# Two-layer modulated mixer with Fourier, pooling and attention branches

A Trainium2 kernel in Tile, and a series of changes to it. Each change is traced through the code, then its result is given.

Each layer normalises and modulates 128-token tiles into F32R high and low parts `H`, then projects them chunk by chunk on the tensor engine, with three accumulating matmuls per product (high-high and the two cross terms) in one-bank PSUM tiles of tag `x`. The chunks feed a Fourier mixer, a pooling mixer and an attention stage, whose gated results go through an output projection. Modulation and gate sums run in large part on the vector engine, in generators such as `gate_rows`, which `next` advances between projections. Weights and tables arrive by DMA from the SP and ACT queues. Most large SBUF tiles share tag `t5` (28 slots) and most small ones tag `e2` (9 slots), and the framework derives all semaphores and slot releases from the accesses to each tile.

## The inputs

The reference program's inputs, by name, type and shape:

~~~text
x: float32 [1, 1024, 1024]
c: float32 [1, 1024]
ctx: float32 [1, 256, 1024]
c_ctx: float32 [1024]
norm_g: float32 [2, 1024]
w_mod: float32 [2, 1024, 3072]
b_mod: float32 [2, 3072]
w_in: float32 [2, 1024, 3072]
w_fourier: float32 [2, 4, 64, 64]
w_pool: float32 [2, 4, 64, 64]
pool_scale: float32 [2, 256]
qk_norm_g: float32 [2, 2, 64]
lam_vecs: float32 [2, 4, 64]
subln_g: float32 [2, 128]
w_out: float32 [2, 1024, 1024]
~~~

## The kernel

This version passes the check below. Parts that the changes do not touch are left out, as marked.

~~~python
import math
import numpy as np
import concourse.bass as bass
import concourse.bacc as bacc
import concourse.tile as tile
from concourse import mybir
from concourse.bass_utils import run_bass_kernel_spmd
F32 = mybir.dt.float32
F32R = mybir.dt.float32r
AF = mybir.ActivationFunctionType
ALU = mybir.AluOpType
AX = mybir.AxisListType
PSUM = bass.MemoryType.PSUM
DRAM = bass.MemoryType.DRAM
D = 1024
SEQ = 1024
CTX = 256
NTOK = SEQ + CTX
KT = D // 128
NH = 4
EPS = 1e-6
MULT, ADD, SUB = ALU.mult, ALU.add, ALU.subtract
GATE_F, IN_A, GATE_P, IN_B, GATE_T0, GATE_T1, IN_K0, IN_K1, IN_Q0, IN_Q1, IN_V0, IN_V1 = range(12)
CHUNK_COL = [2048, 0, 2304, 256, 2560, 2816, 1024, 1280, 512, 768, 1536, 1792]
def build(tc, I, out):
    nc = tc.nc
    pe, act, dve, pool, sp = nc.tensor, nc.scalar, nc.vector, nc.gpsimd, nc.sync
    cpool = tc.alloc_tile_pool(name="const", bufs=1)
    big = tc.alloc_tile_pool(name="big", bufs=28)
    wp = tc.alloc_tile_pool(name="w", bufs=2)
    e2p = tc.alloc_tile_pool(name="e2", bufs=9)
    smp = tc.alloc_tile_pool(name="sm", bufs=12)
    PSP = {}
    drp = tc.alloc_tile_pool(name="dr", bufs=1, space=DRAM)
    cnt = [0]
    def nm(s):
        cnt[0] += 1
        return f"{s}_{cnt[0]}"
    def T5(shape, dt=F32):
        return big.tile(shape, dt, tag="t5", name=nm("t5"))
    def E2(shape=(128, 512), dt=F32):
        return e2p.tile(list(shape), dt, tag="e2", name=nm("e2"))
    def SM(n=1, dt=F32):
        return smp.tile([128, n], dt, tag=f"sm{n}", name=nm("sm"), bufs={1: 16, 4: 14}.get(n, 4))
    def ps_phase(which):
        if PSP:
            PSP["pool"].release()
        PSP["pool"] = tc.alloc_tile_pool(name=nm("ps"), bufs=8 if which == "A" else 2, space=PSUM, reuse_waits="tile")
    def PS(dt=F32):
        return PSP["pool"].tile([128, 1536], dt, tag="S", name=nm("S"))
    def PX(dt=F32, n=512):
        return PSP["pool"].tile([128, n], dt, tag="x", name=nm("x"))
    def C(shape, name, dt=F32):
        return cpool.tile(shape, dt, name=name)
    def const(name, shape, key=None):
        t = C(shape, name)
        act.dma_start(t, I[key or name])
        return t
    cT = C([128, KT, 2], "cT")
    sp.dma_start(cT, I["cT"])
    ones = C([128, 128], "ones")
    dve.memset(ones, 1.0)
    mhalf = C([128, 8], "mhalf")
    dve.memset(mhalf, -0.5)
    sc = C([128, KT, 2], "sc")
    th = SM(16)
    act.activation(th[:, 0:1], ones[:, 0:1], AF.Tanh)
    act.activation(th, cT.rearrange("p k t -> p (k t)"), AF.Tanh, scale=0.5)
    dve.scalar_tensor_tensor(sc.rearrange("p k t -> p (k t)"), th, 1.0, cT.rearrange("p k t -> p (k t)"), ADD, MULT)
    dve.tensor_scalar(sc, sc, 0.5, None, MULT)
    ident = const("ident", [128, 128])
    ngT = const("ngT", [128, 2, KT])
    bmodT = const("bmodT", [128, 2, 16])
    poolw = const("poolw", [128, 2])
    pooledge = const("pooledge", [128, 2, 16])
    pscT = const("pscT", [128, 2, 2])
    identR = C([128, 128], "identR", F32R)
    shiftT = [C([128, KT, 2], f"shiftT{l}") for l in range(2)]
    scaleT = [C([128, KT, 2], f"scaleT{l}") for l in range(2)]
    lamneg = [C([128, 1], f"lamneg{l}") for l in range(2)]
    sublnR = [C([128, 128], f"subln{l}") for l in range(2)]
    xpart = [drp.tile([10, 128, D], F32, name=f"xpart{l}") for l in range(2)]
    x1 = drp.tile([10, 128, D], F32, name="x1")
    qd = [drp.tile([10, 128, 512], F32, name=f"qd{l}") for l in range(2)]
    r1 = C([128, 10], "r1")
    gsd = [drp.tile([10, 128, 512], F32, name=f"gsd{l}") for l in range(2)]
    growd = [[drp.tile([128, D], F32, name=f"growd{l}_{t}") for t in range(2)] for l in range(2)]
    def lam_setup(l):
        lam_init = 0.8 - 0.6 * math.exp(-0.3 * l)
        lv = E2([128, 4, 64])
        act.dma_start(lv.rearrange("p a b -> p (a b)"), I["lam"][l:l + 1].partition_broadcast(128)[:, 0, :])
        pr = E2([128, 2, 64])
        dve.tensor_tensor(pr, lv[:, 0:4:2, :], lv[:, 1:4:2, :], MULT)
        s2 = SM(2)
        dve.tensor_reduce(s2, pr, AX.X, ADD)
        act.activation(s2, s2, AF.Exp)
        t = SM(1)
        dve.tensor_tensor(t, s2[:, 1:2], s2[:, 0:1], SUB)
        dve.tensor_scalar(lamneg[l], t, -lam_init, None, ADD)
        sg = E2([128, 128])
        act.dma_start(sg, I["subln"][l:l + 1].partition_broadcast(128)[:, 0, :])
        dve.tensor_scalar(sublnR[l], sg, 0.5 * (1.0 - lam_init), None, MULT)
    def mod_finish(l, k, sh, scl):
        n = sh.shape[1]
        def cols(t, o):
            return t[:, l, o + k:o + k + n].unsqueeze(2).to_broadcast([128, n, 2])
        dve.tensor_tensor(shiftT[l][:, k:k + n, :], sh, cols(bmodT, 0), ADD)
        t = SM(16)
        tv = t.rearrange("p (k t) -> p k t", t=2)[:, 0:n, :]
        dve.tensor_tensor(tv, scl, cols(bmodT, 8), ADD)
        dve.tensor_scalar(tv, tv, 1.0, None, ADD)
        dve.tensor_tensor(scaleT[l][:, k:k + n, :], tv, cols(ngT, 0), MULT)
    def mod0_load(q):
        ws = []
        for kp in range(KT // 2):
            w = T5([128, 2, 512])
            sp.dma_start(w, I["wmS"][q, 2 * kp:2 * kp + 2].rearrange("k p c -> p k c"))
            ws.append(w)
        return ws
    def mod0_mm(ws, half_way=None):
        ps = PX()
        for k in range(KT):
            if k == KT // 2 and half_way:
                half_way()
            pe.matmul(ps[0:2, :], lhsT=sc[:, k, :], rhs=ws[k // 2][:, k % 2, :], start=(k == 0), stop=(k == KT - 1))
        return ps
    def mod0_fin(q, pm):
        row = E2()
        dve.tensor_copy(row[0:2, :], pm[0:2, :])
        ps = PX()
        psv = ps[:, 0:8].rearrange("p (i c t) -> p i c t", i=2, c=2)
        for i in range(4):
            pe.transpose(ps[:, 2 * i:2 * i + 2], row[0:2, i * 128:i * 128 + 128], ident[0:2, 0:2])
        mod_finish(0, 2 * q, psv[:, 0], psv[:, 1])
    def mod0_acc(ws, acc):
        for k in range(KT):
            for i in range(2):
                w = ws[k // 2][:, k % 2, i * 256:i * 256 + 256]
                for t in range(2):
                    a, sk = acc[:, 2 * i + t, :], sc[:, k, t:t + 1]
                    if k == 0:
                        dve.tensor_scalar(a, w, sk, None, MULT)
                    else:
                        dve.scalar_tensor_tensor(a, w, sk, a, MULT, ADD)
            yield
    def mod0_sum(q, acc):
        ps = PX()
        psv = ps[:, 0:8].rearrange("p (i c t) -> p i c t", i=2, c=2)
        for i in range(2):
            for ct in range(2):
                for t in range(2):
                    pe.matmul(psv[:, i, ct, t:t + 1], lhsT=acc[:, 2 * i + t, ct * 128:ct * 128 + 128],
                              rhs=ones[:, 0:1], start=True, stop=True)
        mod_finish(0, 2 * q, psv[:, 0], psv[:, 1])
    def mod_acc(src, c0, sides, res, eng2=None):
        acc = T5([128, 2, 512])
        res.append(acc)
        ws = []
        def load(kp):
            w = T5([128, 2, 512])
            act.dma_start(w, src[2 * kp:2 * kp + 2, :, c0:c0 + 512].rearrange("k p c -> p k c"))
            ws.append(w)
        load(0)
        load(1)
        yield
        for k in range(KT):
            for s in sides:
                a, w, sk = acc[:, s, :], ws[k // 2][:, k % 2, :], sc[:, k, s:s + 1]
                if k == 0:
                    dve.tensor_scalar(a, w, sk, None, MULT)
                else:
                    dve.scalar_tensor_tensor(a, w, sk, a, MULT, ADD)
            if k % 2 and k // 2 + 2 < KT // 2:
                load(k // 2 + 2)
            yield
    def gate_rows(l, src, c0, sides):
        for hf in range(2):
            accs = []
            yield from mod_acc(src, c0 + hf * 512, sides, accs)
            for s in sides:
                bm = E2()
                sp.dma_start(bm, I["bmodg"][l:l + 1, hf * 512:hf * 512 + 512].partition_broadcast(128)[:, 0, :])
                yield
                yield
                ps = PX()
                pe.matmul(ps, lhsT=ones, rhs=accs[0][:, s, :], start=True, stop=True)
                dve.tensor_tensor(bm, ps, bm, ADD)
                sp.dma_start(growd[l][s][:, hf * 512:hf * 512 + 512], bm)
    def mod1():
        m1 = C([128, 2, KT, 2], "m1")
        m1v = m1.rearrange("p a k t -> p (a k) t")
        def total(q, acc):
            for s in range(2):
                ps = PX()
                for ct in range(4):
                    pe.transpose(ps[:, ct * 128:ct * 128 + 128], acc[:, s, ct * 128:ct * 128 + 128], ident)
                dve.tensor_reduce(m1v[:, 4 * q:4 * q + 4, s], ps.rearrange("p (c e) -> p c e", c=4), AX.X, ADD)
        last = None
        for q in range(4):
            accs = []
            for n, _ in enumerate(mod_acc(I["wmB"], q * 512, (0, 1), accs)):
                if n == 4 and last is not None:
                    total(q - 1, last)
                yield
            last = accs[0]
        for _ in range(3):
            yield
        total(3, last)
        mod_finish(1, 0, m1[:, 0], m1[:, 1])
    def x_load(src, j):
        x = T5([128, D])
        sp.dma_start(x, src[j])
        return x
    def x_rms(x, r):
        ss = SM(2)
        for hf in range(2):
            if hf:
                yield
            sq = E2()
            act.activation(sq, x[:, hf * 512:hf * 512 + 512], AF.Square, accum_out=ss[:, hf:hf + 1])
        pool.tensor_tensor(r, ss[:, 0:1], ss[:, 1:2], ADD)
        pool.tensor_scalar(r, r, 1.0 / D, EPS, MULT, ADD)
        pool.tensor_tensor(r, r, mhalf[:, 0:1], ALU.pow)
    GROUPS = {0: (0, 1, 2, 3), 1: (4, 5, 6, 7), 2: (8, 9)}
    def h_block(l, k, g, xn, H, on_act=False):
        tiles = GROUPS[g]
        s = 1 if g == 2 else 0
        n = 128 * len(tiles)
        c0 = tiles[0] * 128
        ps = PX()
        for i, j in enumerate(tiles):
            pe.transpose(ps[:, i * 128:i * 128 + 128], xn[j][:, k * 128:k * 128 + 128], ident)
        hf = E2()
        sc1, sh1 = scaleT[l][:, k, s:s + 1], shiftT[l][:, k, s:s + 1]
        if on_act:
            act.activation(hf[:, :n], ps[:, :n], AF.Identity, scale=sc1, bias=sh1)
        else:
            dve.tensor_scalar(hf[:, :n], ps[:, :n], sc1, sh1, MULT, ADD)
        act.activation(H[k][0][:, c0:c0 + n], hf[:, :n], AF.Copy)
        eng = dve if g == 2 else pool
        eng.tensor_tensor(H[k][1][:, c0:c0 + n], hf[:, :n], H[k][0][:, c0:c0 + n].bitcast(F32), SUB)
    wsrc = []
    for l in range(2):
# ... lines 244 to 248 left out
    def w_dma():
        if wsrc:
            src, a, b = wsrc.pop(0)
            sts = []
            for hf in range(2):
                st = wp.tile([128, a // 2, b], F32, tag="st", name=nm("st"), bufs=2)
                sp.dma_start(st, src[:, hf * (a // 2):(hf + 1) * (a // 2), :])
                sts.append(st)
            wst.append((sts, a, b))
    def w_pieces(lo_eng):
        sts, a, b = wst.pop(0)
        hi = wp.tile([128, a, b], F32R, tag="wh", name=nm("wh"))
        lo = wp.tile([128, a, b], F32R, tag="wl", name=nm("wl"))
        wready.append((hi, lo))
        for hf, st in enumerate(sts):
            sl = slice(hf * (a // 2), (hf + 1) * (a // 2))
            act.activation(hi[:, sl, :], st, AF.Copy)
            lo_eng[hf].tensor_tensor(lo[:, sl, :], st, hi[:, sl, :].bitcast(F32), SUB)
            yield
    def w_split(lo_eng=(dve, pool)):
        if wst:
            for _ in w_pieces(lo_eng):
                pass
    def w_get(*lo_eng):
        w_split(*lo_eng)
        w_dma()
        return wready.pop(0)
    def cols(ntok):
        return [(c0, min(512, ntok - c0)) for c0 in range(0, ntok, 512)]
    def proj_T_k(ps, H, W, ct, ntok, k, only=None):
        n = 3 * k
        for wi, hi in ((0, 0), (0, 1), (1, 0)):
            for p, (c0, m) in zip(ps, cols(ntok)):
                if only is None or c0 // 512 in only:
                    pe.matmul(p[:, :m], lhsT=W[wi][:, k, ct * 128:ct * 128 + 128],
                              rhs=H[k][hi][:, c0:c0 + m], start=(n == 0), stop=(n == 3 * KT - 1))
            n += 1
    def proj_T(H, W, ct, ntok, *parts):
        ps = [PX() for _ in cols(ntok)]
        for part in parts or (None,):
            for k in range(KT):
                proj_T_k(ps, H, W, ct, ntok, k, part)
        return ps
    def proj_tok(H, W, npair, post):
        for p in range(npair):
            bank = PX()
            for i in range(2):
                j = 2 * p + i
                n = 0
                for k in range(KT):
                    for hi, wi in ((0, 0), (0, 1), (1, 0)):
                        pe.matmul(bank[:, i * 256:i * 256 + 256], lhsT=H[k][hi][:, j * 128:j * 128 + 128],
                                  rhs=W[wi][:, k, :], start=(n == 0), stop=(n == 3 * KT - 1))
                        n += 1
            post(p, bank)
    def fourier_tabs(l):
        tabs = [E2([128, 4, 128]) for _ in range(5)]
        for i in range(4):
            sp.dma_start(tabs[i], I["dft"][:, i])
        sp.dma_start(tabs[4], I["dftc"])
        return tabs
    def fourier_load(l, ct):
        cs = E2([128, 4, 128])
        sp.dma_start(cs[:, 0:2, :], I["cd"])
        sp.dma_start(cs[:, 2, :], I["wfb"][l, ct])
        return cs
# ... lines 315 to 328 left out
    def fourier_fft(A, ntok):
        RT = math.sqrt(0.5)
        F = T5([128, 10, 128])
# ... lines 332 to 344 left out
        dve.scalar_tensor_tensor(F[:, 6, :], e[:, 2, :], -RT, d[:, 0, :], MULT, ADD)
        dve.scalar_tensor_tensor(F[:, 3, :], e[:, 3, :], -RT, d[:, 2, :], MULT, SUB)
        dve.scalar_tensor_tensor(F[:, 7, :], e[:, 3, :], -RT, d[:, 2, :], MULT, ADD)
        if ntok > SEQ:
            dve.tensor_tensor(F[:, 8, :], A[:, 1024:1152], A[:, 1152:1280], ADD)
            dve.tensor_tensor(F[:, 9, :], A[:, 1024:1152], A[:, 1152:1280], SUB)
        n = ntok // 128
        hi, lo = [T5([128, 10, 128], F32R) for _ in range(2)]
        act.activation(hi[:, :n, :], F[:, :n, :], AF.Copy)
        pool.tensor_tensor(lo[:, :n, :], F[:, :n, :], hi[:, :n, :].bitcast(F32), SUB)
        return hi, lo
    def fourier_chan(F, M, ntok):
        U = [T5([128, 4, 256]) for _ in range(2)]
        def pair(z0, m0, z1, m1):
            ps = PX()
            for i, z, m in ((0, z0, m0), (1, z1, m1)):
                for n, (f, w) in enumerate(((0, 0), (0, 1), (1, 0))):
                    pe.matmul(ps[:, i * 256:i * 256 + 256], lhsT=F[f][:, z, :], rhs=M[w][:, m, :], start=(n == 0), stop=(n == 2))
            return ps[:, 0:256], ps[:, 256:512]
        a, b = pair(0, 0, 1, 0)
        act.activation(U[0][:, 0, :], a, AF.Copy)
        act.activation(U[1][:, 0, :], b, AF.Copy)
        for k in (1, 2, 3):
            a, b = pair(2 * k, 0, 2 * k + 1, 1)
            c = E2([128, 256])
            act.activation(c, b, AF.Copy)
            hi, lo = U[0][:, k, :], U[1][:, 4 - k, :]
            if k == 2:
                hi, lo = lo, hi
            dve.tensor_tensor(hi, a, c, ADD)
            dve.tensor_tensor(lo, a, c, SUB)
        if ntok > SEQ:
            V = T5([128, 2, 256])
            a, b = pair(8, 0, 9, 0)
            act.activation(V[:, 0, :], a, AF.Copy)
            act.activation(V[:, 1, :], b, AF.Copy)
            U.append(V)
        return U
    def fourier_tok(Us, tabs, gs, ntok):
        zf = T5([128, NTOK])
        def part2(half, U):
            py = PX()
            for i in range(4 if half < 2 else 2):
                if half < 2:
                    co, si = tabs[half][:, i, :], tabs[2 + half][:, i, :]
                else:
                    co, si = tabs[4][:, i, :], tabs[4][:, 2 + i, :]
                pe.matmul(py[:, i * 128:i * 128 + 128], lhsT=U[:, i, 0:128], rhs=co, start=True, stop=False)
                pe.matmul(py[:, i * 128:i * 128 + 128], lhsT=U[:, i, 128:256], rhs=si, start=False, stop=True)
            if half < 2:
                def v(t):
                    return t[:, 0:SEQ].rearrange("p (b a) -> p a b", a=8)[:, half * 4:half * 4 + 4, :]
                yv = py.rearrange("p (a b) -> p a b", a=4)
            else:
                def v(t):
                    return t[:, SEQ:NTOK].rearrange("p (b a) -> p a b", a=2)
                yv = py[:, 0:256].rearrange("p (a b) -> p a b", a=2)
            dve.tensor_tensor(v(zf), yv, v(gs), MULT)
        for half, U in enumerate(Us):
            part2(half, U)
        hi = T5([128, NTOK], F32R)
        lo = T5([128, NTOK], F32R)
        act.activation(hi[:, :ntok], zf[:, :ntok], AF.Copy)
        pool.tensor_tensor(lo[:, :ntok], zf[:, :ntok], hi[:, :ntok].bitcast(F32), SUB)
        return hi, lo
    def pooling(l, ct, wpb, gs, b, ntok):
        psc = pscT[:, l, ct:ct + 1]
        zs = []
        for c0, L in ((0, SEQ), (SEQ, CTX)):
            if c0 >= ntok:
                continue
            Lp = L + 16
            new = T5 if c0 == 0 else E2
            u = new([128, Lp])
            dve.memset(u[:, 0:8], 0.0)
            dve.memset(u[:, 8 + L:Lp], 0.0)
            for q0 in range(0, L, 512):
                m = min(512, L - q0)
                ps = PX()
                pe.matmul(ps[:, :m], lhsT=wpb, rhs=b[:, c0 + q0:c0 + q0 + m], start=True, stop=True)
                act.activation(u[:, 8 + q0:8 + q0 + m], ps[:, :m], AF.Copy, scale=psc)
            s2 = new([128, Lp])
            s4 = new([128, Lp])
            dve.tensor_tensor(s2[:, 1:Lp], u[:, 0:Lp - 1], u[:, 1:Lp], ADD)
            if ct == 0:
                pool.tensor_tensor(s4[64:128, 2:Lp - 1], s2[64:128, 1:Lp - 2], s2[64:128, 3:Lp], ADD)
            else:
                dve.tensor_tensor(s4[:, 2:Lp - 1], s2[:, 1:Lp - 2], s2[:, 3:Lp], ADD)
                dve.tensor_tensor(s2[:, 4:Lp - 3], s4[:, 2:Lp - 5], s4[:, 6:Lp - 1], ADD)
                dve.tensor_tensor(s4[64:128, 8:Lp - 8], s2[64:128, 4:Lp - 12], s2[64:128, 12:Lp - 4], ADD)
            for part, t in ((slice(0, 64), s2), (slice(64, 128), s4)):
                ed = SM(16)
                for e0, o in ((8, 0), (L, 8)):
                    dve.tensor_tensor(ed[part, o:o + 8], t[part, e0:e0 + 8], pooledge[part, ct, o:o + 8], MULT)
                    dve.tensor_tensor(ed[part, o:o + 8], ed[part, o:o + 8], u[part, e0:e0 + 8], SUB)
                dve.scalar_tensor_tensor(u[part, 8:8 + L], t[part, 8:8 + L], poolw[part, ct:ct + 1],
                                         u[part, 8:8 + L], MULT, SUB)
                for e0, o in ((8, 0), (L, 8)):
                    dve.tensor_copy(u[part, e0:e0 + 8], ed[part, o:o + 8])
            dve.tensor_tensor(u[:, 8:8 + L], u[:, 8:8 + L], gs[:, c0:c0 + L], MULT)
            zs.append((u, c0, L))
        hi = T5([128, NTOK], F32R)
        lo = T5([128, NTOK], F32R)
        for u, c0, L in zs:
            act.activation(hi[:, c0:c0 + L], u[:, 8:8 + L], AF.Copy)
            (dve if ct else pool).tensor_tensor(lo[:, c0:c0 + L], u[:, 8:8 + L], hi[:, c0:c0 + L].bitcast(F32), SUB)
        return hi, lo
    def layer(l, src, dst, carry):
        full = l == 0
        ntokA = NTOK if full else SEQ
        npA = ntokA // 256
        nA = ntokA // 128
        def gate_post(ps):
            t = T5([128, NTOK])
            g = T5([128, NTOK])
            for p, (c0, m) in zip(ps, cols(ntokA)):
                act.activation(t[:, c0:c0 + m], p[:, :m], AF.Tanh, scale=0.5)
                dve.scalar_tensor_tensor(g[:, c0:c0 + m], t[:, c0:c0 + m], 1.0, p[:, :m], ADD, MULT)
            return g
        def copy_post(ps):
            t = T5([128, NTOK])
            for p, (c0, m) in zip(ps, cols(ntokA)):
                act.activation(t[:, c0:c0 + m], p[:, :m], AF.Copy)
            return t
        ps_phase("A")
        H = [None] * KT
        def newH(k):
            if H[k] is None:
                H[k] = [T5([128, NTOK], F32R) for _ in range(2)]
        if full:
            xn, rx = {}, {}
            def x_in(*js):
                for j in js:
                    xn[j] = x_load(src, j)
            def rms(*js):
                for j in js:
                    rx[j] = SM(1)
                    for _ in x_rms(xn[j], rx[j]):
                        pass
            def norm(*js):
                for j in js:
                    dve.tensor_scalar(xn[j], xn[j], rx[j], None, MULT)
            def hb(k, g, on_act):
                newH(k)
                h_block(l, k, g, xn, H, on_act)
            def gk(k, *gs):
                for ct in range(2):
                    proj_T_k(psg[ct], H, W, ct, ntokA, k, gs)
            wm = [mod0_load(q) for q in range(3)]
            w_dma()
            x_in(0, 1, 2, 3, 4, 5, 6, 7, 8, 9)
            ms = [mod0_mm(wm[0])]
            ms.append(mod0_mm(wm[1], lambda: mod0_fin(0, ms[0])))
            ms.append(mod0_mm(wm[2], lambda: mod0_fin(1, ms[1])))
            w_split()
            W = wready.pop(0)
# ... lines 501 to 504 left out
            at[0] += [lambda: rms(0, 1, 2, 3), lambda: norm(0, 1), lambda: mod0_fin(2, ms[2]), lambda: norm(2, 3)]
            for n, j in enumerate((4, 5, 6, 7, 8, 9)):
                at[n] += [lambda j=j: rms(j)]
                at[n + 1] += [lambda j=j: norm(j)]
            for n in range(8, 16):
                at[n] += [lambda: next(acc)]
            at[18] += [lambda: mod0_sum(3, a3)]
            for n in range(len(items) + 3):
# ... lines 513 to 516 left out
                if n == 0:
                    w3 = mod0_load(3)
                    acc = mod0_acc(w3, a3)
                    w_dma()
                if n >= 3:
                    gk(*items[n - 3])
                if n == 20:
                    dve.tensor_copy(identR, ident)
                    pool.tensor_scalar(pscT, pscT, 0.5, 0.0, MULT, ADD)
                    tabs = fourier_tabs(l)
# ... lines 527 to 530 left out
        else:
# ... lines 532 to 539 left out
            W = wready.pop(0)
            for k in range(k, KT):
                newH(k)
                h_block(l, k, 0, xn, H)
            psg = [[PX() for _ in cols(ntokA)] for _ in range(2)]
            hb = iter(range(KT))
            for k in range(KT):
                if k >= KT - 1:
                    h_block(l, next(hb), 1, xn, H)
                for ct in range(2):
                    proj_T_k(psg[ct], H, W, ct, ntokA, k, (0,))
                if k in (0, 1, 3, 7):
                    next(tail, None)
# ... lines 553 to 557 left out
            for k in range(-2, KT + 0):
                if (h := next(hb, None)) is not None:
                    h_block(l, h, 1, xn, H)
                if 0 <= k < KT:
                    for ct in range(2):
                        proj_T_k(psg[ct], H, W, ct, ntokA, k, (1,))
                if 0 <= k - 0 < KT:
                    h_block(l, k - 0, 2, xn, H)
        if not full:
            tabs = fourier_tabs(l)
        Ms = [fourier_mix(cs) for cs in css]
        gF = [gate_post(p) for p in psg]
        W = w_get()
        FF = []
        for ct in range(2):
            ps = proj_T(H, W, ct, ntokA, *[(0,), (1,), (2,)][:3 if full else 2]) if ct == 0 else proj_T(H, W, ct, ntokA)
            a = copy_post(ps)
            FF.append(fourier_fft(a, ntokA))
        W = w_get()
        gP, zr = [], []
        for ct in range(2):
            Us = fourier_chan(FF[ct], Ms[ct], ntokA)
            gP.append(gate_post(proj_T(H, W, ct, ntokA)))
            zr.append(fourier_tok(Us, tabs, gF[ct], ntokA))
        wpb = [E2([128, 128]) for _ in range(2)]
        for ct in range(2):
            sp.dma_start(wpb[ct], I["wpb"][l, ct])
        lam_setup(l)
        bg = gate_rows(0, I["wmG"], 0, (0, 1)) if full else gate_rows(1, I["wmB"], 2048, (0,))
        W = w_get()
        bb = []
        for ct in range(2):
            ps = proj_T(H, W, ct, ntokA)
            for _ in range(7):
                next(bg, None)
            bb.append(copy_post(ps))
        def tok_gate(c):
            def post(p, bank):
                t = E2()
                act.activation(t, bank, AF.Tanh, scale=0.5)
                g = E2()
                dve.scalar_tensor_tensor(g, t, 1.0, bank, ADD, MULT)
                pool.tensor_tensor(g.rearrange("p (a b) -> p a b", b=128), g.rearrange("p (a b) -> p a b", b=128),
                                   sublnR[l].unsqueeze(1).to_broadcast([128, 4, 128]), MULT)
                for i in range(2):
                    sp.dma_start(gsd[l][2 * p + i, :, c * 256:c * 256 + 256], g[:, i * 256:i * 256 + 256])
                for _ in range(3):
                    next(bg, None)
            return post
        W = w_get()
        tg = tok_gate(0)
        def pool_mix(ct):
            zr.append(pooling(l, ct, wpb[ct], gP[ct], bb[ct], ntokA))
        def post(p, bank):
            tg(p, bank)
            if p == npA - 1:
                for _ in bg:
                    pass
                pool_mix(0)
        proj_tok(H, W, npA, post)
        W = w_get()
# ... lines 619 to 622 left out
        def r_load(n):
            if n < 2 * nA:
                hf, j = divmod(n, nA)
                x = E2()
                sp.dma_start(x, src[j][:, hf * 512:hf * 512 + 512])
                xs.append(x)
        r_load(0)
        r_load(1)
        def grow_load(hf):
            gs = []
            for s in range(2 if full else 1):
                g = E2()
                sp.dma_start(g, growd[l][s][:, hf * 512:hf * 512 + 512])
                gs.append(g)
            return gs
        grow_next = grow_load(0)
        for hf in range(2):
            W = w_get()
            sl = slice(hf * 512, hf * 512 + 512)
            grow = grow_next
            for j in range(nA):
                if hf == 0 and j == nA - 3:
                    grow_next = grow_load(1)
                ps = PX()
                n = 0
                for k in range(4):
                    for zi, wi in ((0, 0), (0, 1), (1, 0)):
                        pe.matmul(ps, lhsT=zr[k][zi][:, j * 128:j * 128 + 128], rhs=W[wi][:, k, :],
                                  start=(n == 0), stop=(n == 11))
                        n += 1
                t = E2()
                dve.tensor_tensor(t, ps, grow[0 if j < 8 else 1], MULT)
                x = xs.pop(0)
# ... lines 656 to 659 left out
        gq = e2p.tile([128, 256], F32, tag="gq", name=nm("gq"), bufs=1)
        sp.dma_start(gq, I["qkg"][l:l + 1].partition_broadcast(128)[:, 0, :])
        rt = [E2([128, 8, 64]) for _ in range(2)]
        sp.dma_start(rt[0], I["rcos"])
        sp.dma_start(rt[1], I["rsin"])
        tabs = []
        for qk in range(2):
            for cs in range(2):
                t = E2([128, 8, 64])
                o = (qk * 2 + cs) * 64
                pool.tensor_tensor(t, rt[cs], gq[:, o:o + 64].unsqueeze(1).to_broadcast([128, 8, 64]), MULT)
                tabs.append(t)
        rq = smp.tile([128, 10, 8], F32, tag="rq", name=nm("rq"), bufs=1)
        ks = {}
        late = []
        def k_late():
            if late:
                p, c, t1, ss = late.pop()
                t3 = t1.rearrange("p t m e -> p (t m) e")
                dve.tensor_tensor(t3, t3, ss.unsqueeze(2).to_broadcast([128, 8, 64]), MULT)
                for m in range(4):
                    kd = ks[4 * c + m][:, 2 * p:2 * p + 2, :]
                    act.activation(kd[:, :, 0:64], t1[:, :, m, :], AF.Copy)
                    (dve if m % 2 else pool).tensor_tensor(kd[:, :, 64:128], t1[:, :, m, :], kd[:, :, 0:64].bitcast(F32), SUB)
        def qk_post(qk, c):
            def post(p, bank):
                sq = E2()
                act.activation(sq, bank, AF.Square)
                ss = SM(8)
                dve.tensor_reduce(ss, sq.rearrange("p (a b) -> p a b", b=64), AX.X, ADD)
                pool.tensor_scalar(ss, ss, 1.0 / 64, EPS, MULT, ADD)
                pool.tensor_tensor(ss, ss, mhalf, ALU.pow)
                if qk == 0:
                    pool.tensor_scalar(rq[:, 2 * p:2 * p + 2, 4 * c:4 * c + 4],
                                       ss.rearrange("p (a b) -> p a b", b=4), 0.125, 0.0, MULT, ADD)
                b3 = bank.rearrange("p (t m e) -> p t m e", t=2, m=4)
                t1 = E2([128, 2, 4, 64])
                if p < 4:
                    cg = tabs[qk * 2][:, 2 * p:2 * p + 2, :].unsqueeze(2).to_broadcast([128, 2, 4, 64])
                    dve.tensor_tensor(t1, b3, cg, MULT)
                    t2 = sq.rearrange("p (t m e) -> p t m e", t=2, m=4)
                    for o in range(2):
                        sg = tabs[qk * 2 + 1][:, 2 * p:2 * p + 2, 32 * o:32 * o + 32].unsqueeze(2)
                        dve.tensor_tensor(t2[:, :, :, 32 * o:32 * o + 32], b3[:, :, :, 32 * (1 - o):32 * (1 - o) + 32],
                                          sg.to_broadcast([128, 2, 4, 32]), MULT)
                    pool.tensor_tensor(t1, t1, t2, ADD)
                else:
                    g = gq[:, qk * 128:qk * 128 + 64].unsqueeze(1).to_broadcast([128, 8, 64])
                    dve.tensor_tensor(t1.rearrange("p t m e -> p (t m) e"), bank.rearrange("p (a e) -> p a e", e=64), g, MULT)
                if qk == 0:
                    for i in range(2):
                        sp.dma_start(qd[l][2 * p + i, :, c * 256:c * 256 + 256], t1[:, i].rearrange("p m e -> p (m e)"))
                else:
                    k_late()
                    late.append((p, c, t1, ss))
                next(bg, None)
            return post
        for c in range(2):
            W = w_get()
# ... lines 719 to 722 left out
        for c in range(2):
            W = w_get()
            proj_tok(H, W, npA, qk_post(0, c))
        st = {}
        def q_load(j):
            new = T5 if j >= 8 else E2
            q = new([128, 512])
            sp.dma_start(q, qd[l][j])
            gsr = new([128, 512])
            sp.dma_start(gsr, gsd[l][j])
            st[j] = dict(g=gsr, q=q)
# ... lines 734 to 746 left out
        def heads(u):
            return (u[1],) if u[1] >= 0 else range(NH)
        def q_split(u, half=0):
# ... lines 750 to 753 left out
            for h in hs[2 * half:2 * half + 2:2]:
                n = min(2, len(hs))
                if n == 1:
                    qs = e2p.tile([128, 2, 192], F32R, tag="qs", name=nm("qs"), bufs=2)
# ... lines 758 to 782 left out
        def rng(u):
            return (SEQ, CTX) if u[0] >= 8 else (0, NTOK)
        def score(u, m):
            s = st[u]
            k0, nk = rng(u)
            S = PS()
            for i, h in enumerate(heads(u)):
                for f in range(2):
                    for c in range(0, nk, 512):
                        n = min(512, nk - c)
                        pe.matmul(S[:, i * nk + c:i * nk + c + n], lhsT=s["qT"][i][:, m * 2 + f, :],
                                  rhs=kT[2 * h + m][:, k0 + c:k0 + c + n], start=(f == 0), stop=(f == 1))
            s["S%d" % m] = S
        def row_max(u, m):
            s = st[u]
            hs, nk = heads(u), rng(u)[1]
            nh = len(hs)
            S = s["S%d" % m]
            mx = SM(nh)
            dve.tensor_reduce(mx, S[:, :nh * nk].rearrange("p (h k) -> p h k", h=nh), AX.X, ALU.max)
            nb = SM(nh)
            rqs = rq[:, u[0], 2 * hs[0] + m:2 * hs[-1] + m + 1:2]
            dve.scalar_tensor_tensor(nb, mx, -1.0, rqs, MULT, MULT)
            s["S"].append((S, nb, rqs))
        def expo(u, m):
# ... lines 808 to 810 left out
            if u == units[0]:
                p = wp.tile([128, NTOK], F32, tag="wl" if m else "wh", name=nm("p"))
# ... lines 813 to 844 left out
        def p_trans(u, t0):
# ... lines 846 to 855 left out
            PT = s["PT"][:, t0:t0 + n, :].rearrange("p a b -> p (a b)")
# ... lines 857 to 889 left out
        def z_out(u):
            s = st[u]
            for i, h in enumerate(heads(u)):
                g = st[u[0]]["g"][:, h * 128:h * 128 + 128]
                dve.scalar_tensor_tensor(g, s["o"][:, i * 128:i * 128 + 128], s["r"][:, i:i + 1], g, MULT, MULT)
        def z_trans(j):
            s = st[j]
            ps = PX()
            for h in range(NH):
                pe.transpose(ps[:, h * 128:h * 128 + 128], s["g"][:, h * 128:h * 128 + 128], ident)
            zh = E2([128, 4, 128], F32R)
            zl = E2([128, 4, 128], F32R)
            act.activation(zh.rearrange("p a b -> p (a b)"), ps, AF.Copy)
            s["zh"], s["zl"], s["zp"] = zh, zl, ps
        def z_low(j):
            s = st[j]
            dve.tensor_tensor(s["zl"].rearrange("p a b -> p (a b)"), s["zp"],
                              s["zh"].rearrange("p a b -> p (a b)").bitcast(F32), SUB)
        def out_load(j):
            st[j]["x"] = T5([128, D])
            sp.dma_start(st[j]["x"], xpart[l][j])
        PIECES = [(0, 512, 2), (512, 512, 3)]
        ENDS = {} if full else {6: [(0, 256, 3), (256, 256, 5), (512, 256, 5), (768, 256, 6)],
# ... lines 913 to 931 left out
        def tile_rms(j):
            x = st[j]["x"]
            yield from x_rms(x, r1[:, j:j + 1])
            if j in (4, 5, 6, 7):
                kept[j] = x
                yield
                dve.tensor_scalar(x, x, r1[:, j:j + 1], None, MULT)
# ... lines 939 to 945 left out
        N = len(units)
# ... lines 947 to 955 left out
            def post(p, bank):
                bv = bank.rearrange("p (t h e) -> p t h e", t=2, h=2)
                for hh in range(2):
                    act.activation(vs[hh][:, 2 * p:2 * p + 2, :], bv[:, :, hh, :], AF.Copy)
                for _ in range(5):
                    if k_groups:
                        k_trans(*k_groups.pop(0))
                if between:
                    next(between)
                elif p == 2:
                    q_split(units[0])
                    q_split(units[1])
                elif p == 4:
                    q_trans(units[0])
# ... lines 970 to 1053 left out
        def wa_split():
            for _ in range(2):
                yield from w_pieces((pool, pool))
                Wa.append(wready.pop(0))
                w_dma()
# ... lines 1059 to 1101 left out
def _tables():
# ... lines 1103 to 1106 left out
    col = np.tile(np.arange(64), rows).astype(f4)
    ar = (row[:, None] * inv[None, :]).astype(f4).astype(np.float64)
    ac = (col[:, None] * inv[None, :]).astype(f4).astype(np.float64)
    ang = np.concatenate([ar, ac, ar, ac], axis=-1)
    sign = np.concatenate([-np.ones(32), np.ones(32)])
    t = {}
    lay = lambda v: np.ascontiguousarray(v.reshape(8, 128, 64).transpose(1, 0, 2)).astype(f4)
# ... lines 1114 to 1116 left out
    def dft(L, nk1):
        k = np.arange(nk1)[None, :, None] + nk1 * np.arange(128)[None, None, :]
        a = 2 * np.pi * ((n2 * k) % L) / L
        s = 0.5 / math.sqrt(L * 64)
        return np.cos(a) * s, np.sin(a) * s
# ... lines 1122 to 1132 left out
    t["cd"] = cd.astype(f4)
    t["ident"] = np.eye(128, dtype=f4)
    pw = np.zeros((128, 2))
    pedge = np.zeros((128, 2, 16))
    for g, w in enumerate((2, 4, 8, 16)):
        ct, p0 = g // 2, 64 * (g % 2)
        lo, hi = w // 2, w - w // 2 - 1
        pw[p0:p0 + 64, ct] = 1.0 / w
        for e in range(16):
            L = 256
            tt = e if e < 8 else L - 16 + e
            n = min(tt + hi, L - 1) - max(tt - lo, 0) + 1
            pedge[p0:p0 + 64, ct, e] = 1.0 / n
    t["poolw"] = pw.astype(f4)
    t["pooledge"] = pedge.astype(f4)
    return t
def _layout(x, c, ctx, c_ctx, norm_g, w_mod, b_mod, w_in, w_fourier, w_pool, pool_scale,
            qk_norm_g, lam_vecs, subln_g, w_out):
    A = lambda v: np.asarray(v)
# ... lines 1152 to 1154 left out
    a["ngT"] = A(norm_g).reshape(2, 8, 128).transpose(2, 0, 1)
    wm = A(w_mod)
    a["wmS"] = wm[0, :, :2048].reshape(8, 128, 2, 4, 256).transpose(3, 0, 1, 2, 4).reshape(4, 8, 128, 512)
    a["wmG"] = wm[0, :, 2048:].reshape(8, 128, 1024)
    a["wmB"] = wm[1].reshape(8, 128, 3072)
    bm = A(b_mod)
    a["bmodT"] = bm[:, :2048].reshape(2, 16, 128).transpose(2, 0, 1)
    a["bmodg"] = bm[:, 2048:]
    perm = np.arange(64).reshape(2, 2, 16).transpose(1, 0, 2).reshape(64)
    wi = A(w_in)
    cols = []
    for ch in range(12):
        cc = np.arange(CHUNK_COL[ch], CHUNK_COL[ch] + 256)
        if ch in (IN_K0, IN_K1, IN_Q0, IN_Q1):
            cc = cc.reshape(4, 64)[:, perm].reshape(256)
        cols.append(cc)
    w = wi[:, :, np.concatenate(cols)].reshape(2, 8, 128, 12, 256)
    a["w_in"] = w.transpose(0, 3, 2, 1, 4)
    for key, src in (("wfb", A(w_fourier)), ("wpb", A(w_pool))):
        bd = np.zeros((2, 2, 128, 128), np.float32)
        for g in range(4):
            s = slice(64 * (g % 2), 64 * (g % 2) + 64)
            bd[:, g // 2, s, s] = src[:, g]
        a[key] = bd
    a["pscT"] = A(pool_scale).reshape(2, 2, 128).transpose(2, 0, 1)
    g = A(qk_norm_g)[:, :, perm]
    gsw = np.concatenate([g[:, :, 32:], g[:, :, :32]], axis=-1)
    a["qkg"] = np.stack([g, gsw], axis=2).reshape(2, 256)
    a["lam"] = A(lam_vecs).reshape(2, 256)
    a["subln"] = A(subln_g)
    a["w_out"] = A(w_out).reshape(2, 2, 4, 128, 2, 512).transpose(0, 1, 4, 3, 2, 5)
    return {k: np.ascontiguousarray(v) for k, v in a.items()}
def kernel(**inputs):
    arrays = _layout(**inputs)
    nc = bacc.Bacc("TRN2", target_bir_lowering=False, num_devices=1)
    I = {k: nc.dram_tensor(f"in_{k}_dram", v.shape, mybir.dt.from_np(v.dtype), kind="ExternalInput").ap()
         for k, v in arrays.items()}
    out = nc.dram_tensor("out_0_dram", (8, 128, D), mybir.dt.float32, kind="ExternalOutput").ap()
    with tile.TileContext(nc) as tc:
        build(tc, I, out)
    r = run_bass_kernel_spmd(nc, [{f"in_{k}_dram": v for k, v in arrays.items()}], core_ids=[0])
    return r.results[0]["out_0_dram"].reshape(1, SEQ, D)
~~~

## The check

Each version is built for the chip and then run in the instruction-level simulator with its race detector on. The run must end, and the outputs must be finite and agree with the reference within bounds. A version can fail by a data race (a PSUM bank conflict among them), a semaphore race, a deadlock, NaN or inf, wrong values, a read of memory that it has not written, or a refusal by the build. The simulator fills memory that was never written with NaN and refuses most reads of bytes that still belong to an earlier tile. Tile gives a tile its slot at its first write; tiles of one tag take their slots in the order in which the code first writes them, while other ready work may be reordered; a deadlock over slots is found when the kernel is built.

## Change 1, to the kernel above

~~~diff
--- before.py
+++ after.py
@@ -58,7 +58,8 @@
         return t
     cT = C([128, KT, 2], "cT")
     sp.dma_start(cT, I["cT"])
-    ones = C([128, 128], "ones")
+    onesR = C([128, 128], "ones", F32R)
+    ones = onesR.bitcast(F32)
     dve.memset(ones, 1.0)
     mhalf = C([128, 8], "mhalf")
     dve.memset(mhalf, -0.5)
@@ -180,21 +181,27 @@
             for s in sides:
                 bm = E2()
                 sp.dma_start(bm, I["bmodg"][l:l + 1, hf * 512:hf * 512 + 512].partition_broadcast(128)[:, 0, :])
+                hi, lo = E2(dt=F32R), E2(dt=F32R)
+                act.activation(hi, accs[0][:, s, :], AF.Copy)
+                pool.tensor_tensor(lo, accs[0][:, s, :], hi.bitcast(F32), SUB)
                 yield
                 yield
                 ps = PX()
-                pe.matmul(ps, lhsT=ones, rhs=accs[0][:, s, :], start=True, stop=True)
+                pe.matmul(ps, lhsT=onesR, rhs=hi, start=True, stop=False)
+                pe.matmul(ps, lhsT=onesR, rhs=lo, start=False, stop=True)
                 dve.tensor_tensor(bm, ps, bm, ADD)
                 sp.dma_start(growd[l][s][:, hf * 512:hf * 512 + 512], bm)
     def mod1():
         m1 = C([128, 2, KT, 2], "m1")
         m1v = m1.rearrange("p a k t -> p (a k) t")
         def total(q, acc):
-            for s in range(2):
-                ps = PX()
-                for ct in range(4):
-                    pe.transpose(ps[:, ct * 128:ct * 128 + 128], acc[:, s, ct * 128:ct * 128 + 128], ident)
-                dve.tensor_reduce(m1v[:, 4 * q:4 * q + 4, s], ps.rearrange("p (c e) -> p c e", c=4), AX.X, ADD)
+            ps = PX()
+            psv = ps[:, 0:8].rearrange("p (c t) -> p c t", t=2)
+            for ct in range(4):
+                for s in range(2):
+                    pe.matmul(psv[:, ct, s:s + 1], lhsT=acc[:, s, ct * 128:ct * 128 + 128],
+                              rhs=ones[:, 0:1], start=True, stop=True)
+            dve.tensor_copy(m1v[:, 4 * q:4 * q + 4, :], psv)
         last = None
         for q in range(4):
             accs = []
~~~

The tile `ones` is now declared F32R with an F32 view, `gate_rows` sums `hi` and `lo` by two F32R matmuls, and `total` in `mod1` sums by ones-column matmuls. Two things are to be checked: whether `onesR`, written by `dve.memset` through its F32 view, is a legal operand of an F32R matmul, and whether `psv` holds each column sum in the order `m1v` expects.

`dve.memset(ones, 1.0)` is given the F32 view and writes float32 1.0 into all 128 × 128 words. `onesR` names the same bytes, so the memset is ordered before each matmul that reads them. In `gate_rows`, `onesR` is paired with `hi` and `lo`, both F32R, and 1.0 has an all-zero mantissa, so nothing of it is lost. The matmuls have `start=True`, then `start=False`, on the same 512 columns, so `ps` holds the sum of both parts. The operand is exact and likely legal. In tag `e2`, `bm`, `hi` and `lo` of one side wait over the yields beside the two `wpb` tiles and `t` and `g` of a `tok_gate` post, 2 + 3 + 2 = 7 of nine slots, and a second side starts after the first side's matmuls and store.

In `total`, the matmul for `ct` and `s` contracts `acc[:, s, ct * 128:ct * 128 + 128]` over its 128 partitions and writes column 2·ct + s. `psv[:, ct, s]` is that column, and the copy carries it to row 4q + ct, side `s`, of `m1v`. Each of the eight matmuls is a group of its own. The Trainium skill's page "PSUM — Partial Sum Buffer" states that a starting matmul clears the written bits of its bank and not the data, so the other columns survive and the order holds.

Verdict: it passes the check.

Result: the version passed the check.

## Change 2, on top of change 1

This one passes the check and is taken as given; a later change starts from it.

~~~diff
--- before.py
+++ after.py
@@ -187,8 +187,7 @@
                 yield
                 yield
                 ps = PX()
-                pe.matmul(ps, lhsT=onesR, rhs=hi, start=True, stop=False)
-                pe.matmul(ps, lhsT=onesR, rhs=lo, start=False, stop=True)
+                pe.matmul(ps, lhsT=ones, rhs=accs[0][:, s, :], start=True, stop=True)
                 dve.tensor_tensor(bm, ps, bm, ADD)
                 sp.dma_start(growd[l][s][:, hf * 512:hf * 512 + 512], bm)
     def mod1():
~~~

## Change 3, on top of change 2

~~~diff
--- before.py
+++ after.py
@@ -181,9 +181,6 @@
             for s in sides:
                 bm = E2()
                 sp.dma_start(bm, I["bmodg"][l:l + 1, hf * 512:hf * 512 + 512].partition_broadcast(128)[:, 0, :])
-                hi, lo = E2(dt=F32R), E2(dt=F32R)
-                act.activation(hi, accs[0][:, s, :], AF.Copy)
-                pool.tensor_tensor(lo, accs[0][:, s, :], hi.bitcast(F32), SUB)
                 yield
                 yield
                 ps = PX()
@@ -427,7 +424,8 @@
             for q0 in range(0, L, 512):
                 m = min(512, L - q0)
                 ps = PX()
-                pe.matmul(ps[:, :m], lhsT=wpb, rhs=b[:, c0 + q0:c0 + q0 + m], start=True, stop=True)
+                for n, (wi, hi) in enumerate(((0, 0), (0, 1), (1, 0))):
+                    pe.matmul(ps[:, :m], lhsT=wpb[:, wi, :], rhs=b[hi][:, c0 + q0:c0 + q0 + m], start=(n == 0), stop=(n == 2))
                 act.activation(u[:, 8 + q0:8 + q0 + m], ps[:, :m], AF.Copy, scale=psc)
             s2 = new([128, Lp])
             s4 = new([128, Lp])
@@ -585,9 +583,12 @@
             Us = fourier_chan(FF[ct], Ms[ct], ntokA)
             gP.append(gate_post(proj_T(H, W, ct, ntokA)))
             zr.append(fourier_tok(Us, tabs, gF[ct], ntokA))
-        wpb = [E2([128, 128]) for _ in range(2)]
+        wps = E2([128, 2, 128])
+        sp.dma_start(wps, I["wpb"][l])
+        wpb = [E2([128, 2, 128], F32R) for _ in range(2)]
         for ct in range(2):
-            sp.dma_start(wpb[ct], I["wpb"][l, ct])
+            act.activation(wpb[ct][:, 0, :], wps[:, ct, :], AF.Copy)
+            pool.tensor_tensor(wpb[ct][:, 1, :], wps[:, ct, :], wpb[ct][:, 0, :].bitcast(F32), SUB)
         lam_setup(l)
         bg = gate_rows(0, I["wmG"], 0, (0, 1)) if full else gate_rows(1, I["wmB"], 2048, (0,))
         W = w_get()
@@ -596,7 +597,11 @@
             ps = proj_T(H, W, ct, ntokA)
             for _ in range(7):
                 next(bg, None)
-            bb.append(copy_post(ps))
+            b = [T5([128, NTOK], F32R) for _ in range(2)]
+            for p, (c0, m) in zip(ps, cols(ntokA)):
+                act.activation(b[0][:, c0:c0 + m], p[:, :m], AF.Copy)
+                dve.tensor_tensor(b[1][:, c0:c0 + m], p[:, :m], b[0][:, c0:c0 + m].bitcast(F32), SUB)
+            bb.append(b)
         def tok_gate(c):
             def post(p, bank):
                 t = E2()
@@ -1182,6 +1187,7 @@
             s = slice(64 * (g % 2), 64 * (g % 2) + 64)
             bd[:, g // 2, s, s] = src[:, g]
         a[key] = bd
+    a["wpb"] = a["wpb"].transpose(0, 2, 1, 3)
     a["pscT"] = A(pool_scale).reshape(2, 2, 128).transpose(2, 0, 1)
     g = A(qk_norm_g)[:, :, perm]
     gsw = np.concatenate([g[:, :, 32:], g[:, :, :32]], axis=-1)
~~~

`gate_rows` drops its unused split, and `pooling` multiplies F32R high and low parts of `wpb` and `b` in three accumulating matmuls, with `wpb` laid out anew on the host. Two things are to be checked: whether the `t5` and `e2` slots suffice for the doubled `bb` and the extra `wps`, and whether `wps` and both parts of `wpb` and `b` hold the values each matmul expects.

Before `bb` is built, `t5` holds the 16 tiles of `H`, two of `gP` and four of `zr`, together 22. Each `ct` calls `next(bg, None)` seven times. One half of `gate_rows` yields 9 + 4 = 13 times, so the 14th call opens `hf=1`, runs `load(0)` and `load(1)`, and yields before `acc` is written. The two pairs `b` add four: 22 + 2 + 4 = 28. In the first `tok_gate` post, `dve.tensor_scalar(a, w, sk, None, MULT)` first writes `acc` and needs a 29th slot.

The two `w` tiles are freed by accumulating into this `acc`. The next `ps` of `gate_rows` needs the finished `acc`, and `x` tiles are first written in code order, so every `x` bank after that `ps` waits too. Among those are the banks of `pooling`, which frees `b` and `gP`, of the output loop, which frees `zr`, and of the Q projection, which still reads `H`. No slot frees.

`wps` frees once split, and the host transpose puts block `ct` at `wps[:, ct, :]`, so `e2` and the values hold; `t5` deadlocks.

Verdict: it deadlocks.

Result: the version deadlocked.

~~~text
DeadlockException: Deadlock detected!
Tile t5_282_1618 (needed by I-1697, InstTensorScalarPtr from kernel.py::171) is waiting for a slot of tag 't5' of pool 'big' (bufs=28); all of that tag's slots are held by t5_106_397, t5_107_398, t5_114_424, t5_115_425, t5_144_656, t5_145_657, t5_159_719, t5_160_720, t5_224_1186, t5_229_1220, t5_230_1221, t5_246_1354, t5_251_1388, t5_252_1389, t5_273_1519, t5_274_1520, t5_283_1619, t5_284_1621, t5_285_1623, t5_286_1624, t5_68_295, t5_69_296, t5_82_328, t5_83_329, t5_90_349, t5_91_350, t5_98_370, t5_99_371.
If the tiles on a line above must be live at the same time, raise bufs= for their tag or give some of them another tag.
  line 1205, in kernel: with tile.TileContext(nc) as tc:
~~~

## Change 4, to the kernel above

~~~diff
--- before.py
+++ after.py
@@ -58,7 +58,8 @@
         return t
     cT = C([128, KT, 2], "cT")
     sp.dma_start(cT, I["cT"])
-    ones = C([128, 128], "ones")
+    onesR = C([128, 128], "ones", F32R)
+    ones = onesR.bitcast(F32)
     dve.memset(ones, 1.0)
     mhalf = C([128, 8], "mhalf")
     dve.memset(mhalf, -0.5)
@@ -180,10 +181,14 @@
             for s in sides:
                 bm = E2()
                 sp.dma_start(bm, I["bmodg"][l:l + 1, hf * 512:hf * 512 + 512].partition_broadcast(128)[:, 0, :])
+                hi, lo = E2(dt=F32R), E2(dt=F32R)
+                act.activation(hi, accs[0][:, s, :], AF.Copy)
+                pool.tensor_tensor(lo, accs[0][:, s, :], hi.bitcast(F32), SUB)
                 yield
                 yield
                 ps = PX()
-                pe.matmul(ps, lhsT=ones, rhs=accs[0][:, s, :], start=True, stop=True)
+                pe.matmul(ps, lhsT=onesR, rhs=hi, start=True, stop=False)
+                pe.matmul(ps, lhsT=onesR, rhs=lo, start=False, stop=True)
                 dve.tensor_tensor(bm, ps, bm, ADD)
                 sp.dma_start(growd[l][s][:, hf * 512:hf * 512 + 512], bm)
     def mod1():
~~~

`ones` becomes an F32 view of an F32R tile `onesR`, and `gate_rows` splits `accs[0]` into `hi` and `lo` and sums them with two F32R matmuls. Two things are to be checked: whether the nine `e2` slots can hold `bm`, `hi` and `lo` across the yields, and whether `onesR`, written by `dve.memset` as F32, may feed an F32R matmul.

Tag `e2` has nine slots, and an F32R tile of 512 columns takes the same 2 KiB as an F32 one. While `bg` runs, the two `wpb` tiles are held for `pooling`, which starts only after `bg` is drained. One side adds `bm`, `hi` and `lo`, held over two yields until its matmuls and store. During `bb` those yields return to further `next` calls that write other `e2` tiles only for the second side, so both sides together make 2 + 6 = 8. In a `tok_gate` post, `t` and `g` come before the `next` calls and meet one unfinished side, since the second side starts after the first side's matmuls and store: 2 + 3 + 2 = 7. The slots suffice.

The memset is given `ones`, the F32 view, and writes float32 1.0 over the tile; its mantissa is zero, so F32R represents it exactly. Both matmuls then take F32R patterns on both sides, and the shared bytes order them after the memset. The Trainium skill's page "PSUM — Partial Sum Buffer" says that a matmul without the start flag adds where the written bit is set. The first matmul sets it on all 512 columns, so the second adds `lo`; the operand is likely legal.

Verdict: it passes the check.

Result: the version passed the check.
